# A change to a kernel

A Trainium2 kernel in raw Bass. Each change is traced through the code before it is run; then its result is given, and at the end why.

## The inputs

From the reference program:

~~~python
D_MODEL = 1024
BATCH = 1
SEQ = 512
DEPTH = 2
N_MEM = 256
EPS = 1e-6
MLA_HEADS = 8
MLA_Q_RANK = 384
MLA_KV_RANK = 256
MLA_NOPE = 64
MLA_ROPE = 32
MLA_V = 64
ROPE_BASE = 10000.0
Q_BLOCK = 128
HG_HEADS = 4
HG_KEY = 128
HG_VAL = 128
HG_CHUNK = 64
HG_KW = HG_HEADS * HG_KEY
HG_VW = HG_HEADS * HG_VAL
GM_GROUPS = 4
GM_GROUP_CH = 128
GM_CHUNK = 128
GM_WIDTH = GM_GROUPS * GM_GROUP_CH
X_HEADS = 4
X_HEAD_DIM = D_MODEL // X_HEADS
D_FF = -(-8 * D_MODEL // (3 * 256)) * 256
IN_SIZES = (MLA_Q_RANK, MLA_KV_RANK, MLA_ROPE,
            HG_KW, HG_KW, HG_VW, HG_VW,
            2 * GM_WIDTH,
            3 * D_MODEL)
IN_WIDTH = sum(IN_SIZES)
kernel_name = "hybrid_mla_hgrn2_gmlp_block"
_drawn_inputs = setup_inputs
def setup_inputs(seed: int = 0) -> dict:
    key = jax.random.key(seed)
    ks = iter(jax.random.split(key, 40))
    f32 = jnp.float32
    def w(shape, fan_in):
        return jax.random.normal(next(ks), shape, f32) * fan_in ** -0.5
    def gain(shape):
        return 1.0 + 0.05 * jax.random.normal(next(ks), shape, f32)
    L = DEPTH
    x = jax.random.normal(next(ks), (BATCH, SEQ, D_MODEL), f32)
    mem = jax.random.normal(next(ks), (BATCH, N_MEM, D_MODEL), f32)
    offset = jax.random.randint(next(ks), (BATCH, 1), 0, 1024, dtype=jnp.int32)
    positions = offset + jnp.arange(SEQ, dtype=jnp.int32)[None, :]
    return {
        "x": x, "mem": mem, "positions": positions,
        "mix_norm": gain((L, D_MODEL)),
        "w_in": w((L, D_MODEL, IN_WIDTH), D_MODEL),
        "mla_q_norm": gain((L, MLA_Q_RANK)),
        "mla_w_uq": w((L, MLA_Q_RANK, MLA_HEADS * (MLA_NOPE + MLA_ROPE)), MLA_Q_RANK),
        "mla_kv_norm": gain((L, MLA_KV_RANK)),
        "mla_w_ukv": w((L, MLA_KV_RANK, MLA_HEADS * (MLA_NOPE + MLA_V)), MLA_KV_RANK),
        "hg_lower_bounds": 0.5 * jax.random.normal(next(ks), (L, HG_KW), f32),
        "hg_head_norm": gain((L, HG_VAL)),
        "gm_ln_g": gain((L, GM_WIDTH)),
        "gm_ln_b": 0.02 * jax.random.normal(next(ks), (L, GM_WIDTH), f32),
        "gm_w_s": w((L, GM_GROUPS, GM_CHUNK, GM_CHUNK), GM_CHUNK),
        "gm_b_s": 1.0 + 0.02 * jax.random.normal(next(ks), (L, GM_GROUPS, GM_CHUNK), f32),
        "w_branch_a": w((L, MLA_HEADS * MLA_V, D_MODEL), MLA_HEADS * MLA_V),
        "w_branch_b": w((L, HG_VW, D_MODEL), HG_VW),
        "w_branch_c": w((L, GM_WIDTH, D_MODEL), GM_WIDTH),
        "w_mix_out": w((L, D_MODEL, D_MODEL), D_MODEL),
        "xa_norm": gain((L, D_MODEL)),
        "mem_norm": gain((L, D_MODEL)),
        "xa_w_q": w((L, D_MODEL, D_MODEL), D_MODEL),
        "xa_w_kv": w((L, D_MODEL, 2 * D_MODEL), D_MODEL),
        "xa_w_o": w((L, D_MODEL, D_MODEL), D_MODEL),
        "ffn_norm": gain((L, D_MODEL)),
        "ffn_w_in": w((L, D_MODEL, 2 * D_FF), D_MODEL),
        "ffn_w_out": w((L, D_FF, D_MODEL), D_FF),
        "final_norm": gain((D_MODEL,)),
    }
def setup_inputs(seed=0):
    import zlib
    import numpy as np
    out = dict(_drawn_inputs(seed))
    spreads = {}
    factors = {'mla_q_norm': 8.0,
     'mla_kv_norm': 6.441,
     'hg_lower_bounds': 12.187,
     'gm_ln_g': 3.35,
     'gm_ln_b': 8.0,
     'gm_b_s': 6.175,
     'xa_norm': 8.0,
     'mem_norm': 5.479}
    for name, (base, spread) in spreads.items():
        noise = np.random.default_rng([zlib.crc32(name.encode()), seed]).standard_normal(out[name].shape)
        drawn = base * np.exp(spread * noise) if base else spread * noise
        out[name] = __import__('jax').numpy.asarray(drawn.astype(out[name].dtype))
    for name, factor in factors.items():
        out[name] = (out[name] * factor).astype(out[name].dtype)
    return out
~~~

## The kernel

This version passes the check below. Parts that the changes do not touch are left out, as marked.

~~~python
from contextlib import ExitStack
import numpy as np
import concourse.bass as bass
from concourse import mybir
F32 = mybir.dt.float32
F32R = mybir.dt.float32r
BF16 = mybir.dt.bfloat16
I32 = mybir.dt.int32
ALU = mybir.AluOpType
ACT = mybir.ActivationFunctionType
AX = mybir.AxisListType
P = 128
DM, T, L, NM = 1024, 512, 2, 256
EPS = 1e-6
KT = DM // P
TT = T // P
QR, KVR, NOPE, ROPE, VD, HA = 384, 256, 64, 32, 64, 8
HG, CH = 4, 64
NCH = T // CH
XH, XD = 4, 256
FF = 2816
FT = FF // P
O_CQ, O_CKV = 0, QR
O_KR = O_CKV + KVR
O_HQ = O_KR + ROPE
O_HF, O_HI, O_HG = O_HQ + 512, O_HQ + 1024, O_HQ + 1536
O_GU = O_HQ + 2048
O_GV = O_GU + 512
O_GATE = O_GV + 512
NEG = -1e30
VECS = [("mix_norm", 8, L), ("final_norm", 8, 1), ("xa_norm", 8, L), ("mem_norm", 8, L), ("ffn_norm", 8, L), ("mla_q_norm", 3, L),
        ("mla_kv_norm", 2, L), ("hg_head_norm", 1, L), ("gm_ln_g", 4, L), ("gm_ln_b", 4, L),
        ("hg_lower_bounds", 4, L)]
VROW, VCUR, VN = {}, {}, {}
_r = _c = 0
for _n, _k, _l in VECS:
    VROW[_n], VCUR[_n], VN[_n] = _r, _c, _k
    _r += _k * _l
    _c += _k
VROWS, VCOLS = _r, _c
LEVELS = [32, 16, 8, 4, 2, 1]
NL = len(LEVELS)
CUM, SUF = NL, NL + 1
C_ID, C_TRI, C_IDB, C_NEGB, C_SEG = 0, P, 2 * P, 5 * P // 2, 3 * P
C_MASK = C_SEG + (NL + 2) * P
C_FREQ = C_MASK + (NL + 1) * P
CCOLS = C_FREQ + 2
TABLES = 5
# ... lines 49 to 63 left out
    same = s // CH == t // CH
    c[:, C_SEG + CUM * P:C_SEG + (CUM + 1) * P] = same & (s <= t)
    c[:, C_SEG + SUF * P:C_SEG + (SUF + 1) * P] = same & (s > t)
    c[:, C_MASK + NL * P:C_MASK + (NL + 1) * P] = np.eye(P)
    freq = (10000.0 ** (-np.arange(0, ROPE, 2) / ROPE)).astype(np.float32)
    c[NOPE:NOPE + half, C_FREQ] = freq
    c[NOPE + half:NOPE + ROPE, C_FREQ] = freq
    c[NOPE:NOPE + half, C_FREQ + 1] = -1.0
    c[NOPE + half:NOPE + ROPE, C_FREQ + 1] = 1.0
    return c
def plan():
    u = lambda name, j=0: ("u", name, j)
    p = [u("gv", 0), ("norm", "mix"), ("angle", 0), u("gv", 1), ("lb",), u("gv", 2), ("angle", 1), u("gv", 3), u("hf", 0), ("gm_sum",), ("gm_ws",)]
    p += [u("gu", 0), ("gm_mean",), u("gu", 1), ("gm_var",), ("f_1", 0), u("gu", 2), ("f_2", 0), ("angle", 2), u("gu", 3), ("angle", 3)]
    p += [u("hi", 0), ("f_3", 0), ("gm_vt",), ("angle", 4), u("hq", 0), ("sin",), ("gm_mix",), u("hg", 0), ("hg_vt", 0)]
    for h in range(HG):
        n = h + 1
        more = n < HG
        nxt = [u("hq", n), u("hf", n), u("hi", n), u("hg", n)] if more else [u("cq", 0), u("cq", 1), u("cq", 2), u("gate_b", 0)]
        p += [("hg_lf", h), u("gate_c", 2 * h)]
        p += [("hg_exp", h, 0), nxt[0], u("y_c", 2 * h), ("hg_attn", h, 0), u("gate_c", 2 * h + 1), ("hg_state", h, 0)]
        p += ([("hg_norm", h - 1)] if h else []) + [("hg_exp", h, 1), nxt[1], ("hg_out", h, 0)] + ([("hg_ob", h - 1)] if h else [])
        p += [u("y_c", 2 * h + 1)] + ([("f_1", n)] if more else [])
        p += [("hg_attn", h, 1), nxt[2], ("hg_state", h, 1)] + ([("f_2", n)] if more else []) + [nxt[3], ("hg_out", h, 1)]
        p += [("f_3", n), ("hg_vt", n)] if more else []
    p += [("cq_split",), u("ckv", 0), ("hg_norm", HG - 1), ("norm_q",), u("ckv", 1), ("hg_ob", HG - 1), u("kr"), ("kr_swap",), u("q", 0), ("norm_kv",)]
    p += [("kr_rot",), ("q_swap", 0), u("k", 0), ("q_rot", 0), u("v"), u("gate_b", 1)]
    for h in range(HA):
        p += [("mla_s", h), u("y_b", h)]
        if h + 1 < HA:
            p += [u("q", h + 1), ("q_swap", h + 1), u("k", h + 1), ("mla_t", h), ("q_rot", h + 1)]
            p += [u("gate_b", h + 2) if h + 2 < HA else u("gate_a", 0), ("mla_v", h)]
        else:
            p += [u("gate_a", 1), ("mla_t", h), ("mla_v", h)]
    for j in range(8):
        p += ([u("gate_a", j)] if j > 1 else []) + ([("mem_1",)] if j == 4 else [("mem",)] if j == 6 else []) + [u("y_a", j)]
    p += [u("xk", 0), u("xk", 1)] + [u("mix", j) for j in range(8)]
    p += [u("xk", 2), u("xk", 3), ("norm", "xa"), u("xq", 0), u("xq", 1), u("xq", 2), ("x_s", 0), u("xq", 3), u("xk", 4)]
    p += [("x_s", 1), ("x_t", 0), u("xk", 5)] + [u("xv", j) for j in range(4)] + [("x_t", 1), u("xq", 4), ("x_v", 0)]
    p += [u("xq", 5), u("xk", 6), ("x_s", 2), ("x_v", 1), u("xk", 7), u("xq", 6), ("x_t", 2), u("xq", 7), u("xv", 4), ("x_s", 3)]
    p += [u("xv", 5), u("xv", 6), u("xv", 7), ("x_t", 3), ("x_v", 2), ("x_v", 3)]
    p += [u("xo", j) for j in range(8)]
    for j in range(FT):
        p += [u("fg", j)] + ([("norm", "ffn")] if j == 0 else []) + [u("fu", j)]
    p += [u("fo", j) for j in range(24)]
    return p
PLAN = plan()
READERS_PLAN = list(PLAN)
for _s in (("norm", "mix"), ("norm", "ffn")):
    _i = READERS_PLAN.index(_s)
    READERS_PLAN[_i - 1:_i + 1] = [_s, READERS_PLAN[_i - 1]]
UNITS = [s[1:] for s in PLAN if s[0] == "u"]
UNIT_AT = {s: n for n, s in enumerate(UNITS)}
NU = len(UNITS)
FO_KT = [8, 8, 6]
GATES = [u for u in UNITS if u[0][:5] == "gate_"]
GATE_AT = {u: i for i, u in enumerate(GATES)}
Y_OF = [("y_" + u[0][-1], u[1]) for u in GATES]
NS, NR = 4, 3
LEFT_OUT = UNIT_AT[("k", 4)]
PLACE = [n + (n >= LEFT_OUT) for n in range(NU)]
assert (NU + 1) % NS == 0 and (NU + 1) % NR == 0
def user(place):
    return place - (place >= LEFT_OUT)
def freed(n):
    places = [PLACE[n] + NS] + ([PLACE[n] + 1 + NS] if PLACE[n] + 1 == LEFT_OUT else [])
    return [user(q) for q in places if q != LEFT_OUT and user(q) < NU]
P_OFF = [0, 128, 384, 768]
PT_OFF = [0, 512, 896, 1152]
def shape_of(name, j):
    if name == "cq" or name == "ckv":
        return KT, P
    if name == "kr":
        return KT, NOPE + ROPE
    if name in ("y_a", "y_b", "y_c"):
        return 4, P
    if name == "q":
        return QR // P, NOPE + ROPE
    if name == "k":
        return KVR // P, NOPE
    if name == "v":
        return KVR // P, HA * VD
    if name == "xv":
        return 2, 512
    if name == "fo":
        return FO_KT[j % 3], P
    return KT, P
def build(nc, a, out, known):
    counted = {"mark": {}, "base": {}, "total": {}, "bank": {}, "last": {}}
# ... lines 153 to 155 left out
    with ExitStack() as ctx:
        sems = {}
        def sem(name):
            if name not in sems:
                sems[name] = ctx.enter_context(nc.semaphore(name))
            return sems[name]
        for e in ("tensor", "vector", "scalar", "gpsimd"):
            sem(e + "_done")
        def did(engine, *step):
            count[engine] = count.get(engine, 0) + 1
            counted["mark"][step] = (engine, phase[0], count[engine])
            return sem(engine + "_done"), 1
        def after(l, *step):
            engine, of, n = mark.get(step, ("tensor", "before", 1))
            s = sem(engine + "_done")
            if of == "before":
                return s, n
            b, t = base.get(engine, 1), total.get(engine, 1)
            if of == "after":
                return s, b + L * t + n
            if phase[0] == "after":
                return s, b + (L - 1) * t + n
            return s, l * t + (b + n)
        def own(l, engine):
            n = count.get(engine, 0)
            s = sem(engine + "_done")
            if phase[0] == "before":
                return s, n
            b, t = base.get(engine, 1), total.get(engine, 1)
            return (s, l * t + (b + n)) if phase[0] == "layer" else (s, b + L * t + n)
        def before(l, *step):
            engine, _, n = mark.get(step, ("tensor", "before", 1))
            b, t = base.get(engine, 1), total.get(engine, 1)
            return sem(engine + "_done"), l * t + max(b + n - t, 1)
        def earlier(l, engine):
            b, t = base.get(engine, 1), total.get(engine, 1)
            return sem(engine + "_done"), l * t + b
        def starts(engine):
            phase[0] = "before"
            count[engine] = 0
        def layers(engine):
            counted["base"][engine] = count[engine]
            phase[0] = "layer"
            count[engine] = 0
        def ends(engine):
            counted["total"][engine] = count[engine]
            phase[0] = "after"
            count[engine] = 0
        TILE = 2048
        start = (nc.sbuf_base + 31) // 32 * 32
        def at(name, tile, shape, dt=F32):
            return nc.alloc_sbuf_tensor_at(name, shape, dt, offset=start + int(tile * TILE))
        xT = at("xT", 0, [P, KT, T])
        hH = at("hH", 8, [P, KT, T], F32R)
        hL = at("hL", 16, [P, KT, T], F32R)
        raw = at("raw", 24, [P, NR, 1024])
        wH = at("wH", 30, [P, NS, 1024], F32R)
        wL = at("wL", 38, [P, NS, 1024], F32R)
# ... lines 214 to 217 left out
        ident = at("ident", 51.75, [P, P])
# ... lines 219 to 222 left out
        vecs = at("vecs", 53, [P, P])
# ... lines 224 to 232 left out
        RA, RB, RC = B0 + 8, B0 + 16, B0 + 24
        gate = at("gate", RC, [P, 2, T])
        ytmp = at("ytmp", RC + 2, [P, T])
        sqs = at("sqs", RC + 3, [P, T])
        sq = at("sq", RC + 4, [P, 2, T])
# ... lines 238 to 241 left out
        W = RC + 8
        rh = at("rh", W + 24.75, [P, T])
        gv = at("gv", B0, [P, 4, T])
# ... lines 245 to 300 left out
        xq = at("xq", W + 6, [P, 2, T])
# ... lines 302 to 313 left out
        rows = at("rows", W, [P, P])
# ... lines 315 to 317 left out
        PS = ctx.enter_context(nc.psum_tensor("PS", [P, 8, 512], F32))
        def bank(*step):
            return PS[:, bank_of.get(step, 0), :]
        def col(name, j=0):
            return cur[:, VCUR[name] + j:VCUR[name] + j + 1]
        block = ctx.enter_context(nc.Block())
        def source(l, name, j):
            def cols(w, lo, n, k0=0, kt=None):
                rows_ = w.shape[1] if kt is None else kt * P
                return w[bass.ds(l, 1), k0:k0 + rows_, lo:lo + n].rearrange("o (k p) n -> p (o k) n", p=P)
# ... lines 328 to 355 left out
        def quarter(n):
            c = slice(n * DM // 4, (n + 1) * DM // 4)
            return xin[:, :, c], a["x"][0].rearrange("(i p) d -> p i d", p=P)[:, :, c]
        per_slot = [sum(1 for q in PLACE if q % NR == s) for s in range(NR)]
        @block.sync
        def _(sp):
            starts("sync")
            sp.dma_start(*quarter(0)).then_inc(sem("x_in0"), 16)
            sp.dma_start(rows[0:VROWS, :], a["vectors"]).then_inc(sem("vectors_in"), 16)
            sp.dma_start(*quarter(1)).then_inc(sem("x_in1"), 16)
            layers("sync")
            with sp.Fori(0, L) as l:
                for n, (name, j) in enumerate(UNITS):
                    kt, m = shape_of(name, j)
                    if PLACE[n] >= NR:
                        sp.wait_ge(*after(l, "lo", user(PLACE[n] - NR)))
                    else:
                        sp.wait_ge(*before(l, "lo", user(PLACE[n] - NR + NU + 1)))
                    if (name, j) == ("cq", 0):
                        sp.sem_inc(sem("cq_slot_free"), 1)
                    dst = raw[:, PLACE[n] % NR, 0:kt * m].rearrange("p (k n) -> p k n", k=kt)
                    if name == "v":
                        src = a["mla_w_ukv"][bass.ds(l, 1)].rearrange("o (k p) (h c) -> p (o k) h c", p=P, c=NOPE + VD)
                        dst = dst.rearrange("p k (h c) -> p k h c", c=VD)
                        for k in range(kt):
                            sp.dma_start(dst[:, k], src[:, k, :, NOPE:NOPE + VD]).then_inc(sem(f"raw_in{PLACE[n] % NR}"), 16)
                    else:
                        sp.dma_start(dst, source(l, name, j)).then_inc(sem(f"raw_in{PLACE[n] % NR}"), 16)
            ends("sync")
        n_v = UNIT_AT[("v", 0)]
        def raw_in(l, n):
            s = PLACE[n] % NR
            extra = 1 if PLACE[n_v] % NR == s else 0
            k = sum(1 for q in PLACE[:n + 1] if q % NR == s) + (1 if extra and n >= n_v else 0)
            return sem(f"raw_in{s}"), l * (16 * (per_slot[s] + extra)) + 16 * k
        @block.gpsimd
        def _(pool):
            starts("gpsimd")
            nc.gpsimd.memset(ones[:], 1.0).then_inc(*did("gpsimd", "ones"))
            for kt in range(KT - 1):
                pool.wait_ge(*after(None, "x0", kt))
                if kt >= 3:
                    pool.wait_ge(*after(None, "sqs", "start", kt - 2))
                nc.gpsimd.tensor_tensor(sqs[:] if kt == 0 else sq[:, kt % 2, :], xT[:, kt, :], xT[:, kt, :], ALU.mult)\
                    .then_inc(*did("gpsimd", "sq", "start", kt))
            layers("gpsimd")
            with pool.Fori(0, L) as l:
                for n, (name, j) in enumerate(UNITS):
                    kt, m = shape_of(name, j)
                    w = kt * m
                    pool.wait_ge(*after(l, "hi", n))
                    s, r = PLACE[n] % NS, PLACE[n] % NR
                    nc.gpsimd.tensor_tensor(wL[:, s, 0:w], raw[:, r, 0:w], wH[:, s, 0:w].bitcast(F32), ALU.subtract).then_inc(*did("gpsimd", "lo", n))
            ends("gpsimd")
        @block.tensor
        def _(pe):
            starts("tensor")
            readers, fresh = [None] * 8, [False] * 8
            turn = [0]
            def take(l, step, reader, keep=False):
                b = 7 if keep else turn[0] % 7
                turn[0] += not keep
                if fresh[b]:
                    pe.wait_ge(*before(l, *last_reader.get(b, ("x0", 0))))
                elif readers[b]:
                    pe.wait_ge(*after(l, *readers[b]))
                fresh[b] = False
                readers[b] = reader
                counted["bank"][step] = b
                return PS[:, b, :]
            pe.wait_ge(sem("ident_in"), 16)
            for kt in range(KT):
                b = take(None, ("x_t", kt), ("x0", kt))
                if kt % 2 == 0:
                    pe.wait_ge(sem(f"x_in{kt // 2}"), 16)
                for i in range(TT):
                    last = nc.tensor.transpose(b[:, i * P:(i + 1) * P], xin[:, i, kt * P:(kt + 1) * P], ident[:])
                last.then_inc(*did("tensor", "x_t", kt))
                if kt == 0:
                    b = take(None, ("vecs_t",), ("vecs",))
                    pe.wait_ge(sem("vectors_in"), 16)
                    nc.tensor.transpose(b[:, 0:VROWS], rows[0:VROWS, :], ident[0:VROWS, 0:VROWS]).then_inc(*did("tensor", "vecs_t"))
            pe.wait_ge(*after(None, "x0", KT - 1))
            pe.wait_ge(*after(None, "vecs"))
            layers("tensor")
            def unit(l, name, j):
                n = UNIT_AT[(name, j)]
                s = PLACE[n] % NS
                kts, m = shape_of(name, j)
                pe.wait_ge(*after(l, "lo", n))
                def product(o, xh, xl, first=True, last=True, key=None, k0=0):
                    for k in range(kts):
                        if name == "gv" and j == 0:
                            pe.wait_ge(sem("mix_h_ready"), l * KT + (k + 1))
                        elif key:
                            pe.wait_ge(*after(l, *key(k)))
                        w0, w1 = wH[:, s, k * m:(k + 1) * m], wL[:, s, k * m:(k + 1) * m]
                        nc.tensor.matmul(o, w0, xh(k0 + k), start=(first and k == 0), stop=False)
                        nc.tensor.matmul(o, w0, xl(k0 + k), start=False, stop=False)
                        ins = nc.tensor.matmul(o, w1, xh(k0 + k), start=False, stop=(last and k == kts - 1))
                    return ins
                me = ("u", name, j)
                tile = lambda t: (lambda k: t[:, k, :])
                from_h = ("gv", "gu", "hq", "hf", "hi", "hg", "cq", "ckv", "kr", "gate_a", "gate_b", "gate_c", "xq", "fg", "fu")
                if name in from_h:
                    key = None
                    if name == "xq" and j == 0:
                        key = lambda k: ("h_lo", "xa", k)
                    if name == "fg" and j == 0:
                        key = lambda k: ("h_lo", "ffn", k)
                    o = take(l, me, ("sc", name, j))[0:m, :]
                    ins = product(o, tile(hH), tile(hL), key=key)
                elif name in ("y_a", "y_b", "y_c"):
                    xh, xl = {"a": (oaH, oaL), "b": (obH, obL), "c": (gcH, gcL)}[name[-1]]
                    key = None
                    if j == 0:
                        key = lambda k: ("o_lo", name[-1], k)
                    ins = product(take(l, me, ("ev", name, j)), tile(xh), tile(xl), key=key)
                elif name == "q":
                    if j == 0:
                        pe.wait_ge(*after(l, "cq_lo", 2))
                    ins = product(take(l, me, ("ev", name, j))[0:m, :], tile(cqH), tile(cqL))
# ... lines 478 to 523 left out
            with pe.Fori(0, L) as l:
# ... lines 525 to 527 left out
                for step in PLAN:
# ... lines 529 to 531 left out
                    elif kind == "norm":
                        which = step[1]
                        o = take(l, ("nrm", which), ("std", which))
                        pe.wait_ge(*after(l, "sqs", which))
                        nc.tensor.matmul(o, ones[:], sqs[:], start=True, stop=True).then_inc(*did("tensor", "nrm", which))
                        if which == "ffn":
# ... lines 538 to 694 left out
                    elif kind == "x_s":
                        h = step[1]
                        pe.wait_ge(*after(l, "ev", "xk", 2 * h + 1))
                        pe.wait_ge(*after(l, "xq_lo", 2 * h + 1))
                        for b in range(2):
                            o = take(l, ("x_s", h, b), ("xp", h, 2 * b + 1))
                            for c in range(2):
                                i = 2 * b + c
                                for d in range(2):
# ... lines 704 to 708 left out
                                    ins = nc.tensor.matmul(r, q_lo, k_hi, start=False, stop=(d == 1))
                            ins.then_inc(*did("tensor", "x_s", h, b))
                    elif kind == "x_t":
                        h = step[1]
                        for kb in range(2):
                            o = take(l, ("x_t", h, kb), ("xpt", h, kb))
                            for i in range(TT):
                                if kb == 0:
                                    pe.wait_ge(*after(l, "xpn", h, i))
                                ins = nc.tensor.transpose(o[:, i * P:(i + 1) * P], xp[:, h % 2, i, kb * P:(kb + 1) * P], ident[:])
                            ins.then_inc(*did("tensor", "x_t", h, kb))
                    elif kind == "x_v":
                        h = step[1]
# ... lines 722 to 741 left out
            for i, g in [(0, 0), (1, 0), (2, 0), (3, 0), (0, 1), (1, 1), (2, 1), (3, 1)]:
                if (i, g) == (TT - 1, 1):
                    o = take(None, ("nrm", "final"), ("std", "final"), keep=True)
                    pe.wait_ge(*after(None, "sqs", "final"))
                    for q in range(TT):
                        ins = nc.tensor.matmul(o[:, q:q + 1], sqs[:, q * P:(q + 1) * P], ones[:, 0:1], start=True, stop=True)
# ... lines 748 to 752 left out
                ins.then_inc(*did("tensor", "out_t", i, g))
        @block.scalar
        def _(act):
            starts("scalar")
            act.dma_start(ident[:], a["consts"][:, C_ID:C_ID + P]).then_inc(sem("ident_in"), 16)
            act.dma_start(*quarter(2)).then_inc(sem("x_in2"), 16)
            act.dma_start(*quarter(3)).then_inc(sem("x_in3"), 16)
            def high(l, which, j, gain_):
                nc.scalar.activation(hH[:, j, :], xT[:, j, :], ACT.Copy, scale=gain_).then_inc(*did("scalar", "h_hi", which, j))
            def square_of(l, which, j):
                nc.scalar.activation(sqs[:] if j == 0 else sq[:, j % 2, :], xT[:, j, :], ACT.Square)\
                    .then_inc(*did("scalar", "sq", which, j))
            for kt in range(KT):
                act.wait_ge(*after(None, "x_t", kt))
                nc.scalar.activation(xT[:, kt, :], bank("x_t", kt), ACT.Copy).then_inc(*did("scalar", "x0", kt))
                if kt == KT - 1:
                    continue
                if kt == 0:
                    act.wait_ge(*after(None, "vecs"))
                act.wait_ge(*own(None, "scalar"))
                high(None, "start", kt, vecs[:, VROW["mix_norm"] + kt:VROW["mix_norm"] + kt + 1])
            for t, c0 in ((tri[:], C_TRI), (freq, C_FREQ), (mask[:].rearrange("p n t -> p (n t)"), C_MASK),
                          (identB[:].bitcast(F32), C_IDB), (negB[:].bitcast(F32), C_NEGB)):
                act.dma_start(t, a["consts"][:, c0:c0 + t.shape[-1]]).then_inc(sem("tables_in"), 16)
            layers("scalar")
            def split(l, n):
                kt, m = shape_of(*UNITS[n])
                w = kt * m
                act.wait_ge(*raw_in(l, n))
                if PLACE[n] >= NS:
                    nm, j = UNITS[user(PLACE[n] - NS)]
                    act.wait_ge(*after(l, "u", nm, TT - 1 if nm == "v" else j))
                else:
                    act.wait_ge(*before(l, "u", *UNITS[user(PLACE[n] - NS + NU + 1)]))
                nc.scalar.activation(wH[:, PLACE[n] % NS, 0:w], raw[:, PLACE[n] % NR, 0:w], ACT.Copy).then_inc(*did("scalar", "hi", n))
            def residual(l, j, which, last_unit):
                act.wait_ge(*after(l, "ev", last_unit, j))
                high(l, which, j, col({"mix": "mix_norm", "xa": "xa_norm", "ffn": "ffn_norm"}[which], j))
                if j >= 3:
                    act.wait_ge(*after(l, "sqs", which, j - 2))
                square_of(l, which, j)
            def root(l, which):
                act.wait_ge(*after(l, "nrm", which))
                nc.scalar.activation(rh[:], bank("nrm", which), ACT.Sqrt, scale=1.0 / DM, bias=EPS).then_inc(*did("scalar", "std", which))
            with act.Fori(0, L) as l:
                for n in range(NS):
                    split(l, n)
                act.wait_ge(*earlier(l, "vector"))
                high(l, "mix_last", KT - 1, col("mix_norm", KT - 1))
                square_of(l, "mix_last", KT - 1)
                act.dma_start(gws[:], a["gm_w_s"][bass.ds(l, 1)].rearrange("o g t s -> t (o g) s")).then_inc(sem("gws_in"), 16)
                act.dma_start(gbs[:].rearrange("p g t -> p (g t)"),
                              a["gm_b_s"].rearrange("l g t -> l (g t)")[bass.ds(l, 1), :].broadcast_to([P, T]))\
                    .then_inc(sem("gbs_in"), 16)
                act.dma_start(pos[NOPE:NOPE + ROPE, :], a["positions"].broadcast_to([ROPE, T])).then_inc(sem("pos_in"), 16)
                act.dma_start(seg[:], a["consts"][:, C_SEG:C_SEG + (NL + 2) * P]).then_inc(sem("seg_in"), 16)
                for step in READERS_PLAN:
                    kind = step[0]
                    if kind == "u":
                        name, j = step[1:]
                        n = UNIT_AT[(name, j)]
                        me = ("u", name, j)
                        for q in freed(n):
                            split(l, q)
                        if name in ("gv", "gu"):
                            act.wait_ge(*after(l, "sc", name, j))
                            t = (gv if name == "gv" else gu)[:, j, :]
                            nc.scalar.activation(t, t, ACT.Gelu).then_inc(*did("scalar", "ev", name, j))
                        elif name in ("hq", "hg"):
                            act.wait_ge(*after(l, "sc", name, j))
                            t = (hq if name == "hq" else hsg)[:, j % 2, :]
                            nc.scalar.activation(t, t, ACT.Silu).then_inc(*did("scalar", "ev", name, j))
                        elif name == "hf":
                            act.wait_ge(*after(l, "sc", name, j))
                            nc.scalar.activation(t0[:], t2[:], ACT.Abs).then_inc(*did("scalar", "f_abs", j))
                            act.wait_ge(*own(l, "scalar"))
                            nc.scalar.activation(t0[:], t0[:], ACT.Exp, scale=-1.0).then_inc(*did("scalar", "f_exp", j))
                            act.wait_ge(*own(l, "scalar"))
                            nc.scalar.activation(t1[:], t0[:], ACT.Ln, bias=1.0).then_inc(*did("scalar", "f_ln", j))
                        elif name[:5] == "gate_":
                            i = GATE_AT[(name, j)]
                            act.wait_ge(*after(l, "sc", name, j))
                            nc.scalar.activation(gate[:, i % 2, :], gate[:, i % 2, :], ACT.Sigmoid).then_inc(*did("scalar", "ev", name, j))
                        elif name in ("cq", "ckv"):
                            act.wait_ge(*after(l, "sc", name, j))
                            src = cq[:, j, 0, :] if name == "cq" else ckv[:, j, :]
                            if name == "cq":
                                s_ = sqs[:] if j == 0 else sq[:, j % 2, :]
                            else:
                                s_ = ytmp[:] if j == 0 else csq[:]
                                if j == 0:
                                    act.wait_ge(*after(l, "norm_q_sum"))
                                    act.wait_ge(*after(l, "ev", "y_c", 7))
                            nc.scalar.activation(s_, src, ACT.Square).then_inc(*did("scalar", "ev", name, j))
                            if name == "ckv":
                                nc.scalar.activation(ckH[:, j, :], src, ACT.Copy, scale=col("mla_kv_norm", j)).then_inc(*did("scalar", "ckv_hi", j))
                        elif name == "k":
                            if j < 2:
                                act.wait_ge(*after(l, "kr_roped"))
                                nc.scalar.activation(mk[64:96, j % 2, :], kro[64:96, :], ACT.Copy).then_inc(*did("scalar", "k_rope", j))
                        elif name == "v":
                            for i in range(TT):
                                act.wait_ge(*after(l, "u", name, i))
                                if i == 0:
                                    act.wait_ge(*after(l, "rkt_r"))
                                nc.scalar.activation(mv[:, i, :], bank("u", name, i), ACT.Copy, scale=rkt[:, i:i + 1]).then_inc(*did("scalar", "ev", name, i))
                        elif name == "xk":
                            act.wait_ge(*after(l, *me))
                            nc.scalar.activation(xkH[:, j, :], bank(*me)[:, 0:NM], ACT.Copy).then_inc(*did("scalar", "xk_hi", j))
                        elif name == "xv":
                            if j % 4 == 3:
                                act.wait_ge(*after(l, *me))
                                if j == 3:
                                    act.wait_ge(*after(l, "u", "mix", 7))
                                for i in range(2):
                                    nc.scalar.activation(xvH[:, i, (j // 4) * 512:(j // 4 + 1) * 512], bank("xv", j // 4, i), ACT.Copy)\
                                        .then_inc(*did("scalar", "xv_hi", j // 4, i))
                        elif name == "xq":
                            act.wait_ge(*after(l, "sc", "xq", j))
                            nc.scalar.activation(xqH[:, j, :], xq[:, j % 2, :], ACT.Copy).then_inc(*did("scalar", "xq_hi", j))
                        elif name == "fg":
                            act.wait_ge(*after(l, "sc", name, j))
# ... lines 875 to 1025 left out
                    elif kind == "mem":
                        for k in range(KT):
                            act.wait_ge(*after(l, "m_t", k // 2))
                            nc.scalar.activation(mH[:, k, :], bank("m_t", k // 2)[:, (k % 2) * NM:(k % 2 + 1) * NM], ACT.Copy,
                                                 scale=col("mem_norm", k)).then_inc(*did("scalar", "m_hi", k))
                    elif kind == "x_s":
                        h = step[1]
                        act.wait_ge(*after(l, "xp_max", h))
                        if h >= 2:
                            act.wait_ge(*after(l, "x_t", h - 2, 1))
                        for i in range(TT):
                            nc.scalar.activation(xp[:, h % 2, i, :], bank("x_s", h, i // 2)[:, (i % 2) * NM:(i % 2 + 1) * NM], ACT.Exp,
                                                 scale=float(XD) ** -0.5, bias=smx[:, h % 2, 1, i:i + 1],
                                                 accum_out=smx[:, h % 2, 2, i:i + 1]).then_inc(*did("scalar", "xp", h, i))
                    elif kind == "x_t":
# ... lines 1041 to 1043 left out
                        for kb in range(2):
                            act.wait_ge(*after(l, "x_t", h, kb))
                            nc.scalar.activation(xptH[:, h % 2, kb, :], bank("x_t", h, kb), ACT.Copy).then_inc(*did("scalar", "xpt_hi", h, kb))
                    elif kind == "x_v":
                        h = step[1]
                        for d in range(2):
                            act.wait_ge(*after(l, "x_v", h, d))
                            nc.scalar.activation(xoH[:, 2 * h + d, :], bank("x_v", h, d), ACT.Copy).then_inc(*did("scalar", "xo_hi", 2 * h + d))
                    if kind == "u" and step[1] == "y_a":
                        j = step[2]
                        act.wait_ge(*after(l, "acc", "y_a", j))
                        nc.scalar.activation(mgH[:, j, :], acc[:, j, :], ACT.Copy).then_inc(*did("scalar", "mg_hi", j))
                    if kind == "u" and step[1] == "fu":
                        j = step[2]
                        act.wait_ge(*after(l, "ev", "fu", j))
                        nc.scalar.activation(fH[:, j, :], fm[:, j % 2, :], ACT.Copy).then_inc(*did("scalar", "f_hi", j))
            ends("scalar")
            for kt in range(KT):
                act.wait_ge(*after(None, "ev", "fo", KT - 1) if kt == KT - 1 else (sem("mix_h_ready"), L * KT + kt + 1))
                if kt == KT - 1:
                    nc.scalar.activation(sq[:, kt % 2, :], xT[:, kt, :], ACT.Square).then_inc(*did("scalar", "sq", "final"))
                nc.scalar.activation(xT[:, kt, :], xT[:, kt, :], ACT.Copy, scale=vecs[:, VROW["final_norm"] + kt:VROW["final_norm"] + kt + 1])\
                    .then_inc(*did("scalar", "final_g", kt))
# ... lines 1067 to 1070 left out
            for i in range(TT):
                act.wait_ge(*after(None, "out_t", i, 0))
                nc.scalar.activation(otok[:, i, 0:512], bank("out_t", i, 0), ACT.Copy, scale=rft[:, i:i + 1]).then_inc(*did("scalar", "otok", i, 0))
            for i in range(TT):
                act.wait_ge(*after(None, "otok", i, 0))
# ... lines 1076 to 1079 left out
        def _(dve):
            starts("vector")
            V = nc.vector
            dve.wait_ge(*after(None, "vecs_t"))
            V.tensor_copy(vecs[:, 0:VROWS], bank("vecs_t")[:, 0:VROWS]).then_inc(*did("vector", "vecs"))
            dve.wait_ge(*after(None, "vecs"))
            V.tensor_copy(cur[:, VCUR["mix_norm"]:VCUR["mix_norm"] + KT], vecs[:, VROW["mix_norm"]:VROW["mix_norm"] + KT])\
                .then_inc(*did("vector", "cur", "start"))
            def low_x(l, which, j, hi, gain_):
                dve.wait_ge(*after(l, "h_hi", hi, j))
                V.scalar_tensor_tensor(out=hL[:, j, :], in0=xT[:, j, :], scalar=gain_, in1=hH[:, j, :].bitcast(F32),
                                       op0=ALU.mult, op1=ALU.subtract)\
                    .then_inc(*((sem("mix_h_ready"), 1) if which == "mix" else did("vector", "h_lo", which, j)))
            def add_square(l, which, j, sq_of, last=False):
                if j < 1:
                    return
                dve.wait_ge(*after(l, "sq", sq_of, j))
                dve.wait_ge(*own(l, "vector"))
                V.tensor_tensor(sqs[:], sqs[:], sq[:, j % 2, :], ALU.add).then_inc(
                    *(did("vector", "sqs", which) if last else did("vector", "sqs", which, j)))
            for kt in range(KT - 1):
                low_x(None, "mix", kt, "start", vecs[:, VROW["mix_norm"] + kt:VROW["mix_norm"] + kt + 1])
                add_square(None, "start", kt, "start")
            layers("vector")
            def residual(l, name, j, which, step):
                dve.wait_ge(*after(l, *step))
                V.tensor_tensor(xT[:, j, :], xT[:, j, :], bank(*step) if name != "fo" else bank("fo", j), ALU.add)\
                    .then_inc(*did("vector", "ev", name, j))
                g = {"mix": "mix_norm", "xa": "xa_norm", "ffn": "ffn_norm"}[which]
                for k in ([j - 1] if j else []) + ([KT - 1] if j == KT - 1 and which != "mix" else []):
                    low_x(l, which, k, which, col(g, k))
                    add_square(l, which, k, which, last=(k == KT - 1))
            def mean_sum(l, k):
                dve.wait_ge(*after(l, "ev", "gv", k))
                dve.wait_ge(*own(l, "vector"))
                V.tensor_tensor(gsum[:], gv[:, 0, :] if k == 1 else gsum[:], gv[:, k, :], ALU.add).then_inc(
                    *(did("vector", "gm_mean_sum") if k == 3 else did("vector", "gm_ms", k)))
            def normed(l, me, dst, src, scale):
                V.tensor_tensor(dst, src, scale, ALU.mult).then_inc(*did("vector", *me))
            def low(l, dst, src, hi, waits, *step):
                dve.wait_ge(*after(l, *waits))
                V.tensor_tensor(dst, src, hi.bitcast(F32), ALU.subtract).then_inc(*did("vector", *step))
            def angle_op(k):
                r = slice(NOPE, NOPE + ROPE)
# ... lines 1124 to 1142 left out
            with dve.Fori(0, L) as l:
# ... lines 1144 to 1150 left out
                for step in READERS_PLAN:
# ... lines 1152 to 1156 left out
                    elif kind == "lb":
                        R = VROW["hg_lower_bounds"]
                        lay = lambda t, k: t[:, 4 * k:4 * k + 4]
                        raw_lb = vecs[:, R:R + 4 * L]
                        top = lbw[:, 7, 0:4]
                        dve.wait_ge(*after(None, "vecs"))
                        V.tensor_copy(top, lay(raw_lb, 0)).then_inc(*did("vector", "lb_t"))
                        for k in range(1, L):
# ... lines 1165 to 1167 left out
                        for k in range(L):
                            V.tensor_tensor(lay(lbw[:, 0], k), lay(raw_lb, k), top, ALU.subtract).then_inc(
                                *(did("vector", "lb_shift") if k == L - 1 else did("vector", "lb_s", k)))
                        dve.wait_ge(*after(l, "lb_exp"))
# ... lines 1172 to 1224 left out
                            V.tensor_tensor(gwT[:, g, :], bank("gm_ws")[:, g * P:(g + 1) * P], tri[:], ALU.mult)\
# ... lines 1226 to 1384 left out
                            V.tensor_copy(cur[:, VCUR["mix_norm"]:VCUR["mix_norm"] + KT], vecs[:, bass.ds(l * KT + (VROW["mix_norm"] + KT), KT)])\
# ... lines 1386 to 1397 left out
                                V.tensor_reduce(mx[:, 2 * b:2 * b + 2], bank("x_s", h, b).rearrange("p (i k) -> p i k", i=2), AX.X, ALU.max)\
# ... lines 1399 to 1536 left out
def kernel(**inputs):
# ... lines 1538 to 1543 left out
    for _ in range(3):
        nc = bacc.Bacc("TRN2", target_bir_lowering=False, num_devices=1, dynamic_dma_scratch_size=1024)
        a = {name: nc.dram_tensor("in_" + name, v.shape, mybir.dt.from_np(v.dtype), kind="ExternalInput").ap()
             for name, v in arrays.items()}
        out = nc.dram_tensor("out", (1, T, DM), F32, kind="ExternalOutput").ap()
# ... lines 1549 to 1552 left out
~~~

## The check

Each version is built for the chip and then run in the instruction-level simulator with its race detector on. The run must end, and the outputs must be finite and agree with the reference within bounds. A version can fail by a data race, a semaphore race, a deadlock, NaN or inf, wrong values, a read of memory that it has not written, or a refusal by the build. The simulator fills memory that was never written with NaN and refuses most reads of bytes that still belong to an earlier tile. The race detector takes semaphore waits and drains, with what follows from them, as order. Queue order serves between TensorE's matmuls and transposes, except in the row-tile case below; on another engine it does not order a compute instruction's write after an earlier compute instruction's read, whatever the distance. It also counts as data races, when nothing orders them, two engines on one PSUM bank and 32-partition quadrant, reads included; two matmuls from different row tiles of one tiling mode into one bank and quadrant; and two Pool instructions in which different Q7 cores both read or both write the same 16 partitions, the cores being counted from each operand's start partition. A wait on an engine's compute instruction covers its earlier compute instructions. Most reads of SBUF or PSUM bytes last written under another tensor's name are refused, padding included.

## Change 1, to the kernel above

~~~diff
--- before.py
+++ after.py
@@ -73,7 +73,7 @@
     return c
 def plan():
     u = lambda name, j=0: ("u", name, j)
-    p = [u("gv", 0), ("norm", "mix"), ("angle", 0), u("gv", 1), ("lb",), u("gv", 2), ("angle", 1), u("gv", 3), u("hf", 0), ("gm_sum",), ("gm_ws",)]
+    p = [u("gv", 0), u("gv", 1), ("norm", "mix"), ("angle", 0), ("lb",), u("gv", 2), ("angle", 1), u("gv", 3), u("hf", 0), ("gm_sum",), ("gm_ws",)]
     p += [u("gu", 0), ("gm_mean",), u("gu", 1), ("gm_var",), ("f_1", 0), u("gu", 2), ("f_2", 0), ("angle", 2), u("gu", 3), ("angle", 3)]
     p += [u("hi", 0), ("f_3", 0), ("gm_vt",), ("angle", 4), u("hq", 0), ("sin",), ("gm_mix",), u("hg", 0), ("hg_vt", 0)]
     for h in range(HG):
@@ -98,20 +98,21 @@
     for j in range(8):
         p += ([u("gate_a", j)] if j > 1 else []) + ([("mem_1",)] if j == 4 else [("mem",)] if j == 6 else []) + [u("y_a", j)]
     p += [u("xk", 0), u("xk", 1)] + [u("mix", j) for j in range(8)]
-    p += [u("xk", 2), u("xk", 3), ("norm", "xa"), u("xq", 0), u("xq", 1), u("xq", 2), ("x_s", 0), u("xq", 3), u("xk", 4)]
+    p += [u("xk", 2), u("xk", 3), u("xq", 0), ("norm", "xa"), u("xq", 1), u("xq", 2), ("x_s", 0), u("xq", 3), u("xk", 4)]
     p += [("x_s", 1), ("x_t", 0), u("xk", 5)] + [u("xv", j) for j in range(4)] + [("x_t", 1), u("xq", 4), ("x_v", 0)]
     p += [u("xq", 5), u("xk", 6), ("x_s", 2), ("x_v", 1), u("xk", 7), u("xq", 6), ("x_t", 2), u("xq", 7), u("xv", 4), ("x_s", 3)]
     p += [u("xv", 5), u("xv", 6), u("xv", 7), ("x_t", 3), ("x_v", 2), ("x_v", 3)]
     p += [u("xo", j) for j in range(8)]
     for j in range(FT):
-        p += [u("fg", j)] + ([("norm", "ffn")] if j == 0 else []) + [u("fu", j)]
+        p += [u("fg", j), u("fu", j)] + ([("norm", "ffn")] if j == 0 else [])
     p += [u("fo", j) for j in range(24)]
     return p
 PLAN = plan()
 READERS_PLAN = list(PLAN)
-for _s in (("norm", "mix"), ("norm", "ffn")):
-    _i = READERS_PLAN.index(_s)
-    READERS_PLAN[_i - 1:_i + 1] = [_s, READERS_PLAN[_i - 1]]
+for _s, _n in (("mix", 2), ("xa", 1), ("ffn", 2)):
+    _i = READERS_PLAN.index(("norm", _s))
+    READERS_PLAN[_i - _n:_i + 1] = [("norm", _s)] + READERS_PLAN[_i - _n:_i]
+TWINS = {("gv", 0): ("gv", 1), ("fg", 0): ("fu", 0)}
 UNITS = [s[1:] for s in PLAN if s[0] == "u"]
 UNIT_AT = {s: n for n, s in enumerate(UNITS)}
 NU = len(UNITS)
@@ -392,12 +393,6 @@
         def _(pool):
             starts("gpsimd")
             nc.gpsimd.memset(ones[:], 1.0).then_inc(*did("gpsimd", "ones"))
-            for kt in range(KT - 1):
-                pool.wait_ge(*after(None, "x0", kt))
-                if kt >= 3:
-                    pool.wait_ge(*after(None, "sqs", "start", kt - 2))
-                nc.gpsimd.tensor_tensor(sqs[:] if kt == 0 else sq[:, kt % 2, :], xT[:, kt, :], xT[:, kt, :], ALU.mult)\
-                    .then_inc(*did("gpsimd", "sq", "start", kt))
             layers("gpsimd")
             with pool.Fori(0, L) as l:
                 for n, (name, j) in enumerate(UNITS):
@@ -425,29 +420,48 @@
                 return PS[:, b, :]
             pe.wait_ge(sem("ident_in"), 16)
             for kt in range(KT):
-                b = take(None, ("x_t", kt), ("x0", kt))
+                b = PS[:, kt, :]
+                counted["bank"][("x_t", kt)] = kt
                 if kt % 2 == 0:
                     pe.wait_ge(sem(f"x_in{kt // 2}"), 16)
+                if kt == KT - 1:
+                    pe.wait_ge(*after(None, "vecs"))
                 for i in range(TT):
                     last = nc.tensor.transpose(b[:, i * P:(i + 1) * P], xin[:, i, kt * P:(kt + 1) * P], ident[:])
                 last.then_inc(*did("tensor", "x_t", kt))
                 if kt == 0:
-                    b = take(None, ("vecs_t",), ("vecs",))
+                    counted["bank"][("vecs_t",)] = KT - 1
                     pe.wait_ge(sem("vectors_in"), 16)
-                    nc.tensor.transpose(b[:, 0:VROWS], rows[0:VROWS, :], ident[0:VROWS, 0:VROWS]).then_inc(*did("tensor", "vecs_t"))
-            pe.wait_ge(*after(None, "x0", KT - 1))
-            pe.wait_ge(*after(None, "vecs"))
+                    nc.tensor.transpose(PS[:, KT - 1, 0:VROWS], rows[0:VROWS, :], ident[0:VROWS, 0:VROWS]).then_inc(*did("tensor", "vecs_t"))
             layers("tensor")
+            def twins(l, one, other):
+                us = [(u, PLACE[UNIT_AT[u]] % NS, take(l, ("u", *u), ("sc", *u))) for u in (one, other)]
+                for u in (one, other):
+                    pe.wait_ge(*after(l, "lo", UNIT_AT[u]))
+                for k0 in range(0, KT, 2):
+                    for n, (u, s, o) in enumerate(us):
+                        for k in (k0, k0 + 1):
+                            if n == 0:
+                                pe.wait_ge(*((sem("mix_h_ready"), l * KT + (k + 1)) if u[0] == "gv" else after(l, "h_lo", "ffn", k)))
+                            w0, w1 = wH[:, s, k * P:(k + 1) * P], wL[:, s, k * P:(k + 1) * P]
+                            nc.tensor.matmul(o, w0, hH[:, k, :], start=(k == 0), stop=False)
+                            nc.tensor.matmul(o, w0, hL[:, k, :], start=False, stop=False)
+                            ins = nc.tensor.matmul(o, w1, hH[:, k, :], start=False, stop=(k == KT - 1))
+                        if k == KT - 1:
+                            ins.then_inc(*did("tensor", "u", *u))
             def unit(l, name, j):
+                if (name, j) in TWINS.values():
+                    return
+                if (name, j) in TWINS:
+                    twins(l, (name, j), TWINS[(name, j)])
+                    return
                 n = UNIT_AT[(name, j)]
                 s = PLACE[n] % NS
                 kts, m = shape_of(name, j)
                 pe.wait_ge(*after(l, "lo", n))
                 def product(o, xh, xl, first=True, last=True, key=None, k0=0):
                     for k in range(kts):
-                        if name == "gv" and j == 0:
-                            pe.wait_ge(sem("mix_h_ready"), l * KT + (k + 1))
-                        elif key:
+                        if key:
                             pe.wait_ge(*after(l, *key(k)))
                         w0, w1 = wH[:, s, k * m:(k + 1) * m], wL[:, s, k * m:(k + 1) * m]
                         nc.tensor.matmul(o, w0, xh(k0 + k), start=(first and k == 0), stop=False)
@@ -461,8 +475,6 @@
                     key = None
                     if name == "xq" and j == 0:
                         key = lambda k: ("h_lo", "xa", k)
-                    if name == "fg" and j == 0:
-                        key = lambda k: ("h_lo", "ffn", k)
                     o = take(l, me, ("sc", name, j))[0:m, :]
                     ins = product(o, tile(hH), tile(hL), key=key)
                 elif name in ("y_a", "y_b", "y_c"):
@@ -762,15 +774,15 @@
             def square_of(l, which, j):
                 nc.scalar.activation(sqs[:] if j == 0 else sq[:, j % 2, :], xT[:, j, :], ACT.Square)\
                     .then_inc(*did("scalar", "sq", which, j))
-            for kt in range(KT):
+            for kt in range(KT - 1):
                 act.wait_ge(*after(None, "x_t", kt))
-                nc.scalar.activation(xT[:, kt, :], bank("x_t", kt), ACT.Copy).then_inc(*did("scalar", "x0", kt))
-                if kt == KT - 1:
-                    continue
+                if kt >= 3:
+                    act.wait_ge(*after(None, "sqs", "start", kt - 2))
+                nc.scalar.activation(sqs[:] if kt == 0 else sq[:, kt % 2, :], bank("x_t", kt), ACT.Square).then_inc(*did("scalar", "sq", "start", kt))
                 if kt == 0:
                     act.wait_ge(*after(None, "vecs"))
-                act.wait_ge(*own(None, "scalar"))
-                high(None, "start", kt, vecs[:, VROW["mix_norm"] + kt:VROW["mix_norm"] + kt + 1])
+                nc.scalar.activation(hH[:, kt, :], bank("x_t", kt), ACT.Copy, scale=vecs[:, VROW["mix_norm"] + kt:VROW["mix_norm"] + kt + 1])\
+                    .then_inc(*did("scalar", "h_hi", "start", kt))
             for t, c0 in ((tri[:], C_TRI), (freq, C_FREQ), (mask[:].rearrange("p n t -> p (n t)"), C_MASK),
                           (identB[:].bitcast(F32), C_IDB), (negB[:].bitcast(F32), C_NEGB)):
                 act.dma_start(t, a["consts"][:, c0:c0 + t.shape[-1]]).then_inc(sem("tables_in"), 16)
@@ -795,11 +807,13 @@
                 act.wait_ge(*after(l, "nrm", which))
                 nc.scalar.activation(rh[:], bank("nrm", which), ACT.Sqrt, scale=1.0 / DM, bias=EPS).then_inc(*did("scalar", "std", which))
             with act.Fori(0, L) as l:
-                for n in range(NS):
+                for n in range(2):
                     split(l, n)
                 act.wait_ge(*earlier(l, "vector"))
                 high(l, "mix_last", KT - 1, col("mix_norm", KT - 1))
                 square_of(l, "mix_last", KT - 1)
+                for n in range(2, NS):
+                    split(l, n)
                 act.dma_start(gws[:], a["gm_w_s"][bass.ds(l, 1)].rearrange("o g t s -> t (o g) s")).then_inc(sem("gws_in"), 16)
                 act.dma_start(gbs[:].rearrange("p g t -> p (g t)"),
                               a["gm_b_s"].rearrange("l g t -> l (g t)")[bass.ds(l, 1), :].broadcast_to([P, T]))\
@@ -1097,9 +1111,14 @@
                 dve.wait_ge(*own(l, "vector"))
                 V.tensor_tensor(sqs[:], sqs[:], sq[:, j % 2, :], ALU.add).then_inc(
                     *(did("vector", "sqs", which) if last else did("vector", "sqs", which, j)))
-            for kt in range(KT - 1):
-                low_x(None, "mix", kt, "start", vecs[:, VROW["mix_norm"] + kt:VROW["mix_norm"] + kt + 1])
-                add_square(None, "start", kt, "start")
+            for kt in range(KT):
+                dve.wait_ge(*after(None, "x_t", kt))
+                V.tensor_copy(xT[:, kt, :], bank("x_t", kt)).then_inc(*did("vector", "x0", kt))
+                if kt < KT - 1:
+                    dve.wait_ge(*after(None, "h_hi", "start", kt))
+                    V.scalar_tensor_tensor(out=hL[:, kt, :], in0=bank("x_t", kt), scalar=vecs[:, VROW["mix_norm"] + kt:VROW["mix_norm"] + kt + 1],
+                                           in1=hH[:, kt, :].bitcast(F32), op0=ALU.mult, op1=ALU.subtract).then_inc(sem("mix_h_ready"), 1)
+                    add_square(None, "start", kt, "start")
             layers("vector")
             def residual(l, name, j, which, step):
                 dve.wait_ge(*after(l, *step))
~~~

### Trace

1. The diff, hunk by hunk.
 - `plan()`: `gv 0, gv 1` now precede `("norm","mix")`; `xq 0` precedes `("norm","xa")`; `fg 0, fu 0` precede `("norm","ffn")`.
 - `READERS_PLAN`: moves each norm back over 2, 1 or 2 units. `TWINS` is new.
 - Pool: the seven start squares are removed.
 - PE start: transposes go to `PS[:, kt, :]`, banks 0 to 7, without `take`; `vecs_t` goes to bank 7; waits on `x0` 7 and `vecs` after the loop are dropped, and a `vecs` wait is added at `kt == 7`.
 - PE `twins`: two units interleaved over banks from `take`; `unit` skips the second twin; the keyed waits move into `twins`.
 - ACT start: Square and scaled Copy read the PSUM bank directly, kt 0 to 6; the `x0` copy is gone.
 - ACT layer: two splits, then `mix_last`, then two splits.
 - DVE start: `x0` copies from PSUM to `xT`, and `hL` is made from PSUM.

2. Plan order. Units stay gv 0, gv 1, ..., xk 3, xq 0, ..., fg 0, fu 0, so `UNIT_AT` and `PLACE` do not change. In `READERS_PLAN`, mix: list index of the norm is 2, `_n` = 2, giving norm, gv 0, gv 1. For xa, `_n` = 1 gives xk 3, norm, xq 0, as the readers had before. For ffn, norm, fg 0, fu 0. Readers meet the norm first on ACT and DVE while PE issues it after the twin units.

3. Can that form a cycle? ACT's `root` waits on `nrm`; PE issues `nrm` after the twins, which wait `("lo", UNIT_AT[u])` for both. For mix, places 0 and 1 are split by `range(2)` before anything, and 2 and 3 before the plan loop. For ffn, fu 0 at place p+1 is split by ACT when it handles the user of place p-3, a unit before the norm. The Pool `lo` follows from `hi`. The loads for p and p+1 need `lo` of p-3 and p-2, which are earlier. The twins' two `take` calls wait on readers of earlier steps. For xa, xq 0 is one unit, also split four places earlier. No cycle appears in the printed lines.

4. PE start. kt = 0: wait `x_in0`, transpose into bank 0, then `vecs_t` into bank 7. kt = 1 to 6 use banks 1 to 6, each new, with no reader to await. kt = 7 writes bank 7, holding `vecs_t`; DVE reads that in the `vecs` copy, and `pe.wait_ge(*after(None, "vecs"))` stands before the transpose. That reuse is closed.

5. The squares. ACT kt = 0 writes `sqs`, kt = 1 `sq[:,1]`, kt = 2 `sq[:,0]`, kt = 3 `sq[:,1]` again. The last needs the add of kt = 1, and `if kt >= 3: act.wait_ge(*after(None, "sqs", "start", kt - 2))` names it. kt = 6 waits for the add of 4. DVE's add waits `("sq","start",j)`, and its `own` wait covers the preceding accumulation. The ping-pong is ordered. The removed Pool loop leaves no printed wait naming a Pool square; the marks now name the scalar engine.

6. Does the ACT/DVE exchange deadlock? DVE trip kt waits `h_hi` kt, issued by ACT trip kt, which waits at most for DVE's add of kt - 2. ACT's `vecs` wait at kt = 0 is met by DVE's first copy, which needs only `vecs_t`. This progresses.

7. Who reads a start bank? On ACT at kt = 0:
 `act.wait_ge(*after(None, "x_t", kt))`, then `activation(sqs[:] ..., bank("x_t", kt), ACT.Square)`, then a wait on `vecs`, then `activation(hH[:, kt, :], bank("x_t", kt), ACT.Copy, ...)`. On DVE at kt = 0: `dve.wait_ge(*after(None, "x_t", kt))`, then `V.tensor_copy(xT[:, kt, :], bank("x_t", kt))`. Both engines read bank 0, all 128 partitions and 512 columns, after the same PE increment. Question: does anything order the two?

8. For kt = 0, DVE's earlier waits are on `vecs_t` and `vecs`. Neither involves an ACT instruction. ACT's `vecs` wait is for vector count 1; the `cur` copy is count 2 and the `x0` copy count 3, so it does not cover the copy. ACT's Square and its Copy are thus both unordered with the DVE copy. The later `dve.wait_ge(*after(None, "h_hi", "start", kt))` orders only the `scalar_tensor_tensor` that follows the copy.

9. A middle trip, kt = 3. DVE enters after waiting `h_hi` 2 and `sq` 2. ACT enters Square 3 after `h_hi` 2 by queue and after the add of kt = 1. Both wait `x_t` 3 and read bank 3. DVE's `x0` copy of 3 waits for nothing ACT does in trip 3, and ACT's Square 3 waits for nothing DVE does after trip 1. Unordered again. At kt = 6 the pattern is the same. At kt = 7 ACT has no start trip and DVE alone reads bank 7.

10. Is a read against a read harmless? The Trainium skill's page on PSUM lists a ScalarE read with a VectorE read on one bank and quadrant as a `PSUM_COLLISION`, with colliding readers mostly getting wrong data. The check also counts two engines on one bank and quadrant, reads included. The suspicion stands: a bank conflict, seven times over. Before the change only ACT read the `x_t` banks, and DVE and Pool worked from `xT` in SBUF.

11. Twins against the start banks. If the first `take` calls give banks 0 and 1, gv 0's first matmul waits `mix_h_ready` ≥ 1, incremented by the DVE read of bank 0, itself after ACT's `h_hi` 0. gv 1 starts after the wait for 2, which covers bank 1. The shape of `fresh` setup is left out, but these waits suffice for both banks. Later banks follow the wait for 7 increments and more.

12. ACT in the layer: `mix_last` reads `xT[:,7]`, written by DVE's `x0` 7. `act.wait_ge(*earlier(l, "vector"))` waits for all of DVE's start count, so it is closed. The `hL` write has one PSUM tensor input and one SBUF tensor input, legal for VectorE; the ACT reads of PSUM are legal too.

13. Weighing. The build's orders show no cycle, the operands are legal, and the slots and squares close. The fault is the pair of step 7: ACT's Square and scaled Copy against DVE's `tensor_copy` on the same start bank, with only the common wait on `x_t`. The absence of order holds on every schedule and begins at kt = 0, before the layer loop. The forecast is a data race by PSUM bank conflict.

Verdict before the run: it fails with a data race (chance of passing: 3 in 100).

### Result

The version failed with a data race.

~~~text
PsumBankConflict: PSUM bank conflict (core 0): DVE READ(PS) and the earlier Activation READ(PS) both use PSUM bank 0, partitions 0-31, and nothing orders them: the earlier instruction is Activation instruction #4 and engine DVE is only synchronized with Activation instructions through #0.
Prior Instruction I-9977 : ACT Activation wait:S[tensor_done]>=1 out=[dt.float32@sqs_74_set:[[512, 128], [1, 512]]] in=[dt.float32@PS_set:[[4096, 128], [1, 512]], 0, 1, 0] func=ActivationFunctionType.Square  update:S[scalar_done]++1
Current Instruction I-12988 : DVE TensorCopy wait:S[tensor_done]>=1 out=[dt.float32@xT_49_set:[[4096, 128], [1, 512]]] in=[dt.float32@PS_set:[[4096, 128], [1, 512]]]  update:S[vector_done]++1
~~~

## Trying a fix

Steps 7 to 10 found this fault. Instruction I-9977, Activation #4, is the Square at `kt` 0; I-12988 is DVE's `tensor_copy`. Both read bank 0 after `tensor_done` ≥ 1, and DVE knows ACT only through #0. Each `x0` copy needs `h_hi` of its trip first, for 0 to 6.

~~~diff
--- before.py
+++ after.py
@@ -1114,7 +1114,8 @@
             for kt in range(KT):
                 dve.wait_ge(*after(None, "x_t", kt))
+                if kt < KT - 1:
+                    dve.wait_ge(*after(None, "h_hi", "start", kt))
                 V.tensor_copy(xT[:, kt, :], bank("x_t", kt)).then_inc(*did("vector", "x0", kt))
                 if kt < KT - 1:
-                    dve.wait_ge(*after(None, "h_hi", "start", kt))
                     V.scalar_tensor_tensor(out=hL[:, kt, :], in0=bank("x_t", kt), scalar=vecs[:, VROW["mix_norm"] + kt:VROW["mix_norm"] + kt + 1],
                                            in1=hH[:, kt, :].bitcast(F32), op0=ALU.mult, op1=ALU.subtract).then_inc(sem("mix_h_ready"), 1)
~~~

The `h_hi` wait covers ACT's Square and scaled Copy, so both DVE reads of banks 0 to 6 follow them; bank 7 has only DVE. ACT trip `kt` needs `vecs` and at most the add of `kt - 2`, so no cycle forms, and no count changes. The twins reach banks 0 and 1 after `mix_h_ready` 1 and 2. The remaining risk is a second fault, such as storage shared with `xin` in left-out lines, now that ACT no longer waits for `x_t` 7 before its first two splits. Chance of passing: 85 in 100.

The patched version passed the check.

The pass confirms that waiting for `h_hi` before the `x0` copy cures the conflict; it was not run on a chip. The wait covers ACT's Square as well, because a wait on an engine's compute instruction covers its earlier compute instructions. Given up is the overlap of that copy with ACT's reads of the same bank; the rest of the change stays. The `xin` risk in the forecast was a guess at left-out lines, and no fault of that kind appeared.

## Why change 1 failed

The rule is that two engines on one PSUM bank and 32-partition quadrant need an order, reads included. The check states it.

In the kernel before the change ACT alone read the `x_t` results in PSUM, and Pool and DVE worked from `xT` in SBUF.

It is a fault on a chip too: the Trainium skill's PSUM page reports `PSUM_COLLISION` on 20 of 20 executes for overlapping ScalarE and VectorE reads of one bank and quadrant, mostly with wrong data read. This kernel on a chip: not run.

The trace in hindsight. The forecast of the trace was right. Steps 7 and 8 decided it. The conflict at kt = 0 was reported; the repeats at kt = 1 to 6 follow from the code but were not. Step 11 left the unseen `fresh` setup open. The patched version keeps the plan order, the twins, the fixed start banks and ACT's start lines, so its pass supports, in the simulator, the absence of a cycle found in step 3 and the closure of steps 4, 5 and 11. The exchange of step 6 passed with the `h_hi` wait moved ahead of the `x0` copy, which is a stricter order than the step traced.

To carry over. When a change lets a second engine read or write a PSUM bank directly, check that waits or drains, or what follows from them, order its access against the first engine's accesses to the same bank and quadrant, reads included; a shared wait on the producing transpose orders neither engine against the other.
